# Two-layer transformer forward pass: attention, gated mixing and feed-forward blocks

A Trainium2 kernel in Tile, and a series of changes to it. Each change is traced through the code, then its result is given.

The kernel streams its weights in 128×1024 units through `Stream`: a DMA fills a `raw` tile, ScalarE writes a rounded `whi`, VectorE or GpSimd writes the remainder `wlo`, and three TensorE products per pair keep nearly full fp32 precision. `unit()` hands the units out strictly in the order in which `_layout` packs `parts`, splitting `ahead` = 2 units beyond the one asked for. Sums collect in 2 KiB PSUM banks from `bank()`, and activations and selected weights live in the 13 slots of `quads`. Python generators such as `work()`, `choose()` and `begin()` interleave products and top-k rounds with the head loop, and the framework derives semaphores and slot waits from the traced reads and writes. `out_ln` adds the last `TAIL` units to eight open banks, normalizes each 128-row chunk and transposes it for the next block.

## The inputs

The reference program's inputs, by name, type and shape:

~~~text
x: float32 [1, 512, 1024]
ln_g: float32 [2, 2, 1024]
ln_b: float32 [2, 2, 1024]
rel_bias: float32 [32, 8]
ev_w_in: float32 [1, 1024, 2768]
ev_w_uk: float32 [1, 8, 128, 64]
ev_w_uv: float32 [1, 8, 128, 64]
ev_b_f: float32 [1, 8]
ev_w_o: float32 [1, 1024, 1024]
od_w_in: float32 [1, 1024, 2560]
od_sgu_g: float32 [1, 8, 64]
od_sgu_w: float32 [1, 8, 128, 128]
od_sgu_b: float32 [1, 8, 128]
od_conv_w: float32 [1, 3, 512]
od_w_o: float32 [1, 1024, 1024]
ffn_w_up: float32 [2, 1024, 5632]
ffn_conv_w: float32 [2, 3, 5632]
ffn_w_down: float32 [2, 2816, 1024]
~~~

## The kernel

This version passes the check below.

~~~python
import math
from contextlib import ExitStack
import numpy as np
import concourse.bass as bass
import concourse.tile as tile
from concourse import mybir
F32 = mybir.dt.float32
FR = mybir.dt.float32r
AF = mybir.ActivationFunctionType
ALU = mybir.AluOpType
PSUM = bass.MemoryType.PSUM
AFTER = mybir.DependencyInfo(mybir.DependencyClass.NoSync, mybir.DependencyReason.DATA)
S = 512
D = 1024
NCH = 4
HD = 64
NH = 8
TOPK = 128
FF = 2816
NFF = FF // 128
ALPHA = float(4.0 ** 0.25)
EPS = 1e-5
BIG = 1e30
TAIL = 4
SEQ = "L4BT2SDV3"
POOL_CUT = range(10, 23)
S1, S2, S3, S4 = 4, 3, 1, 2
WARM = 7
def _f(ap):
    return ap.bitcast(F32)
dve = [None]
class Stream:
    def __init__(self, nc, src, raw, parts, ahead):
        self.nc, self.src, self.raw, self.parts = nc, src, raw, parts
        self.n = src.shape[0]
        self.ahead = ahead
        self.got = {}
        self.pending = {}
        self.loaded = 0
        self.split_to = 0
        self.hooks = {}
        self.big = {}
        self.on_pool = ()
    def load_to(self, n):
        while self.loaded < min(n, self.n):
            t = self.raw.tile([128, 1024], F32, name="raw")
            self.nc.sync.dma_start(t, self.src[self.loaded])
            self.pending[self.loaded] = t
            self.loaded += 1
    def _split(self, i):
        nc = self.nc
        self.load_to(i + 1)
        t = self.pending.pop(i)
        if i in self.hooks:
            self.hooks.pop(i)(t)
        if i in self.big:
            q = self.big.pop(i)()
            hi, lo = (q[:, 2 * j:2 * j + 2].rearrange("p a b -> p (a b)") for j in range(2))
        else:
            hi = self.parts.tile([128, 1024], FR, name="whi")
            lo = self.parts.tile([128, 1024], FR, name="wlo")
        nc.scalar.copy(hi, t)
        if i in self.on_pool:
            nc.gpsimd.tensor_tensor(out=lo, in0=t, in1=_f(hi), op=ALU.subtract)
        else:
            dve[0] = nc.vector.tensor_tensor(out=lo, in0=t, in1=_f(hi), op=ALU.subtract)
        self.got[i] = (hi, lo)
    def ready(self, n):
        while self.split_to < min(n, self.n):
            self._split(self.split_to)
            self.split_to += 1
    def get(self, i):
        while self.split_to < min(i + 1 + self.ahead, self.n):
            self._split(self.split_to)
            self.split_to += 1
        return self.got.pop(i)
def _body(ctx, tc, A):
    nc = tc.nc
    E = ctx.enter_context
    cst = E(tc.tile_pool(name="cst", bufs=1))
    quads = E(tc.tile_pool(name="quads", bufs=13))
    rawp = E(tc.tile_pool(name="rawp", bufs=3))
    wp = E(tc.tile_pool(name="wp", bufs=3))
    tmp = E(tc.tile_pool(name="tmp", bufs=8))
    sm = E(tc.tile_pool(name="sm", bufs=4))
    dr = E(tc.tile_pool(name="dr", bufs=1, space=bass.MemoryType.DRAM))
    ps5 = E(tc.tile_pool(name="ps5", bufs=5, space=PSUM))
    ps3 = ExitStack()
    tri = ps3.enter_context(tc.tile_pool(name="tri", bufs=1, space=PSUM))
    more = []
    turnus = [0]
    def bank():
        turnus[0] += 1
        pool = more[0] if more and turnus[0] % 8 >= 5 else ps5
        return pool.tile([128, 512], F32, name="bank")
    def temp():
        return tmp.tile([128, 512], F32, name="temp")
    def quad(dt=FR):
        return quads.tile([128, 4, 512], dt, name="quad")
    ws = Stream(nc, A["ws"], rawp, wp, 2)
    ws.on_pool = POOL_CUT
    base = [0]
    def unit():
        i = base[0]
        base[0] += 1
        return ws.get(i)
    FIRST = 2
    misc = quad()
    xq = [[quad(), quad()], [quad(), quad()]]
    nc.vector.memset(_f(misc[:, 0]), 0.0)
    w0 = [(rawp.tile([128, 1024], F32, name="raw"), wp.tile([128, 1024], FR, name="whi"),
           wp.tile([128, 1024], FR, name="wlo")) for _ in range(FIRST)]
    def load_w(u, hf):
        c = slice(hf * 512, hf * 512 + 512)
        raw, hi, lo = (t[:, c] for t in w0[u])
        nc.sync.dma_start(raw, A["ws"][u][:, c])
        nc.scalar.copy(hi, raw)
        nc.vector.tensor_tensor(out=lo, in0=raw, in1=_f(hi), op=ALU.subtract)
    def load_x(k):
        r = temp()
        nc.sync.dma_start(r, A["xT"][:, k])
        hi, lo = xq[0][k // 4][:, k % 4], xq[1][k // 4][:, k % 4]
        nc.scalar.copy(hi, r)
        nc.vector.tensor_tensor(out=lo, in0=r, in1=_f(hi), op=ALU.subtract)
    load_w(0, 0)
    load_x(0)
    load_w(1, 0)
    for k in (1, 2, 3):
        load_x(k)
    load_w(0, 1)
    load_x(4)
    load_w(1, 1)
    for k in (5, 6, 7):
        load_x(k)
    ws.loaded = ws.split_to = base[0] = FIRST
    ident = cst.tile([128, 128], F32)
    nc.gpsimd.memset(ident, 1.0)
    nc.gpsimd.affine_select(out=ident, in_=ident, pattern=[[-1, 128]], compare_op=ALU.is_equal,
                            fill=0.0, base=0, channel_multiplier=1)
    mhalf = cst.tile([128, 1], F32)
    nc.vector.memset(mhalf, -0.5)
    mhalf8 = cst.tile([128, 8], F32)
    nc.vector.memset(mhalf8, -0.5)
    bf = cst.tile([128, 1], F32)
    nc.gpsimd.dma_start(bf[64:72], A["b_f"])
    def mm3(out, a, b, first, last):
        nc.tensor.matmul(out, a[0], b[0], start=first, stop=False)
        nc.tensor.matmul(out, a[0], b[1], start=False, stop=False)
        return nc.tensor.matmul(out, a[1], b[0], start=False, stop=last)
    def mms(out, a, b, first, last):
        for i, (u, v) in enumerate(((a[0], b[0]), (a[0], b[1]), (a[1], b[0]))):
            nc.tensor.matmul(out, u, v, start=first and i == 0, stop=last and i == 2)
            yield
    def both(*runs):
        runs = list(runs)
        while runs:
            for r in list(runs):
                if next(r, "end") == "end":
                    runs.remove(r)
    def xk(xt, k, a=0, b=S):
        return xt[0][k // 4][:, k % 4, a:b], xt[1][k // 4][:, k % 4, a:b]
    def wk(w, a, b):
        return w[0][:, a:b], w[1][:, a:b]
    def half(w, xt, p, a, b):
        for k in range(8):
            m = mm3(p[:, a:b], wk(w, k * 128, k * 128 + 128), xk(xt, k, a, b), k == 0, k == 7)
        return m
    def proj(w, xt):
        p = bank()
        half(w, xt, p, 0, S)
        return p
    def proj_steps(w, xt, p):
        for k in range(8):
            yield from mms(p, wk(w, k * 128, k * 128 + 128), xk(xt, k), k == 0, k == 7)
    last_mm = [None]
    def proj_t(us, xt, n):
        p = bank()
        for k in range(8):
            o = (k % 2) * 512
            last_mm[0] = mm3(p, xk(xt, k, n * 128, n * 128 + 128), wk(us[k // 2], o, o + 512), k == 0, k == 7)
        return p
    def cut2(hi, lo, p, scale=1.0):
        if scale == 1.0:
            nc.scalar.copy(hi, p)
            dve[0] = nc.vector.tensor_tensor(out=lo, in0=p, in1=_f(hi), op=ALU.subtract)
        else:
            nc.scalar.mul(hi, p, scale)
            dve[0] = nc.vector.scalar_tensor_tensor(out=lo, in0=p, scalar=scale, in1=_f(hi),
                                           op0=ALU.mult, op1=ALU.subtract)
    def load_gb(l, i):
        q = quad(F32)
        for s, src in enumerate((A["ln_g"], A["ln_b"])):
            nc.gpsimd.dma_start(q[:, 2 * s:2 * s + 2].rearrange("p a b -> p (a b)"),
                                src[l, i].partition_broadcast(128))
        return [q[:, j] for j in range(4)]
    def load_res(src, n):
        r = []
        for hf in range(2):
            t = temp()
            nc.gpsimd.dma_start(t, src[n * 128:n * 128 + 128, hf * 512:hf * 512 + 512])
            r.append(t)
        return r
    def ln_chunk(n, ph, res, gb, dst):
        st = sm.tile([128, 2, 6], F32, name="st")
        mv = sm.tile([128, 2], F32, name="mv")
        ve = sm.tile([128, 1], F32, name="ve")
        rs = sm.tile([128, 1], F32, name="rs")
        for hf in range(2):
            nc.vector.scalar_tensor_tensor(out=res[hf], in0=res[hf], scalar=ALPHA, in1=ph[hf],
                                           op0=ALU.mult, op1=ALU.add)
            nc.vector.bn_stats(st[:, hf], res[hf])
        nc.vector.bn_aggr(mv, st)
        nc.vector.tensor_scalar(ve, mv[:, 1:2], EPS, None, op0=ALU.add)
        nc.gpsimd.tensor_tensor(out=rs, in0=ve, in1=mhalf, op=ALU.pow)
        for hf in range(2):
            r = res[hf]
            nc.vector.scalar_tensor_tensor(out=r, in0=r, scalar=mv[:, 0:1], in1=gb[hf],
                                           op0=ALU.subtract, op1=ALU.mult)
            if n < NCH - 1:
                nc.scalar.mul(r, r, rs)
                nc.gpsimd.tensor_tensor(out=r, in0=r, in1=gb[2 + hf], op=ALU.add)
            else:
                nc.vector.scalar_tensor_tensor(out=r, in0=r, scalar=rs, in1=gb[2 + hf],
                                               op0=ALU.mult, op1=ALU.add)
            nc.sync.dma_start(dst[n * 128:n * 128 + 128, hf * 512:hf * 512 + 512], r)
    def ln_turn(n, res, xt, after):
        for hf in range(2):
            r = res[hf]
            p = bank()
            for j in range(4):
                t = nc.tensor.transpose(p[:, j * 128:j * 128 + 128], r[:, j * 128:j * 128 + 128], ident)
                if j == 0 and after is not None:
                    tc.add_manual_dep(t.ins, after.ins.name, AFTER, reason="behind the products that hide the norm")
            c = slice(n * 128, n * 128 + 128)
            cut2(xt[0][hf][:, :, c], xt[1][hf][:, :, c], p.rearrange("p (a b) -> p a b", a=4))
    def out_ln(lhs, nk, res_src, l, i, dst, nbig, last=False, begun=None):
        head = nk - TAIL
        if begun is None:
            pb = [[None, None] for _ in range(NCH)]
            for hf in range(2):
                for n in range(NCH):
                    pb[n][hf] = bank()
            for k in range(head, nk + (0 if last else nbig)):
                ws.big[base[0] + k] = quad
            for k in range(head):
                w = unit()
                for hf in range(2):
                    for n in range(NCH):
                        mm3(pb[n][hf], lhs(k, n), wk(w, hf * 512, hf * 512 + 512), k == 0, False)
        else:
            pb, run = begun
        us = [unit() for _ in range(TAIL)]
        gb = load_gb(l, i)
        xt = None if last else [[quad(), quad()], [quad(), quad()]]
        rs = []
        for n in range(NCH):
            rs.append(load_res(res_src, n))
            while begun is not None and pb[min(n + 1, NCH - 1)][1] is None and next(run, "end") != "end":
                pass
            for hf in range(2):
                for k in range(head, nk):
                    m = mm3(pb[n][hf], lhs(k, n), wk(us[k - head], hf * 512, hf * 512 + 512),
                            k == 0, k == nk - 1)
                if not last and hf == 0 and n >= 2:
                    ln_turn(n - 2, rs[n - 2], xt, m)
            ln_chunk(n, pb[n], rs[n], gb, dst)
            if not last:
                ws.ready(base[0] + n + 1)
        late = None if last else [lambda m, n=n: ln_turn(n, rs[n], xt, m) for n in (2, 3)]
        return xt, late
    def ffn(l, xt, late, res_src, dst, last):
        cw = fcw[l]
        with tc.tile_pool(name=f"ffx{l}", bufs=2) as fx:
            hq = []
            def conv(p, j):
                t = temp()
                nc.scalar.mul(t, p, cw[:, j, 2:3])
                nc.vector.scalar_tensor_tensor(out=t[:, 1:], in0=p[:, :S - 1], scalar=cw[:, j, 1:2], in1=t[:, 1:],
                                               op0=ALU.mult, op1=ALU.add)
                nc.vector.scalar_tensor_tensor(out=t[:, 2:], in0=p[:, :S - 2], scalar=cw[:, j, 0:1], in1=t[:, 2:],
                                               op0=ALU.mult, op1=ALU.add)
                return t
            for i in range(NFF):
                if i % 2 == 0:
                    hq.append(quad() if len(hq) < 9 else fx.tile([128, 4, 512], FR, name="quadx"))
                q = hq[-1]
                if i < 2:
                    if i == 0:
                        first = []
                        for j in range(4):
                            w = unit()
                            p = bank()
                            m = half(w, xt, p, 0, 256)
                            first.append((w, p))
                            if j % 2 == 1:
                                late[j // 2](m)
                        for w, p in first:
                            half(w, xt, p, 256, 512)
                    pg, pv = first[2 * i][1], first[2 * i + 1][1]
                else:
                    pg = proj(unit(), xt)
                    pv = proj(unit(), xt)
                tg = conv(pg, i)
                nc.scalar.activation(tg, tg, AF.Silu)
                tv = conv(pv, NFF + i)
                nc.vector.tensor_tensor(out=tv, in0=tg, in1=tv, op=ALU.mult)
                hi, lo = q[:, i % 2], q[:, 2 + i % 2]
                nc.scalar.copy(hi, tv)
                nc.vector.tensor_tensor(out=lo, in0=tv, in1=_f(hi), op=ALU.subtract)
            def lhs(k, n):
                c = slice(n * 128, n * 128 + 128)
                return hq[k // 2][:, k % 2, c], hq[k // 2][:, 2 + k % 2, c]
            return out_ln(lhs, NFF, res_src, l, 1, dst, 4, last)
    x1 = dr.tile([S, D], F32, name="x1")
    x2 = dr.tile([S, D], F32, name="x2")
    x3 = dr.tile([S, D], F32, name="x3")
    with ExitStack() as m0:
        M = m0.enter_context
        mc = M(tc.tile_pool(name="mc", bufs=1))
        dp = M(tc.tile_pool(name="dp", bufs=3))
        ptp = M(tc.tile_pool(name="ptp", bufs=2))
        OFF = [0, 128, 384, 768]
        q = bank()
        for _ in range(WARM):
            nc.tensor.matmul(q, misc[:, 0, :128], misc[:, 0], start=True, stop=True)
        p0 = [bank() for _ in range(FIRST)]
        for k in range(8):
            for u in range(FIRST):
                a = 128 if u else 0
                w = w0[u][1:]
                mm3(p0[u][:, a:], wk(w, k * 128, k * 128 + 128), xk(xq, k, a), k == 0, k == 7)
        p = p0[0]
        cw = temp()
        nc.scalar.copy(cw, p)
        nc.scalar.copy(misc[0:64, 0], p[0:64])
        nc.vector.tensor_tensor(out=misc[0:64, 1], in0=p[0:64], in1=_f(misc[0:64, 0]), op=ALU.subtract)
        nc.scalar.copy(misc[64:128, 0], _f(misc[0:64, 0]))
        nc.vector.tensor_copy(misc[64:128, 1], _f(misc[0:64, 1]))
        z = temp()
        e = temp()
        one = temp()
        g = slice(64, 72)
        nc.scalar.activation(z[g], cw[g], AF.Identity, bias=bf[g])
        nc.vector.scalar_tensor_tensor(out=e[g], in0=z[g], scalar=-1.0, in1=z[g], op0=ALU.mult, op1=ALU.max)
        nc.scalar.activation(e[g], e[g], AF.Exp, scale=-1.0)
        nc.scalar.activation(e[g], e[g], AF.Ln, bias=1.0)
        nc.vector.scalar_tensor_tensor(out=z[g], in0=z[g], scalar=0.0, in1=e[g], op0=ALU.min, op1=ALU.subtract)
        nc.gpsimd.memset(one[g], 1.0)
        nc.vector.tensor_tensor_scan(out=cw[g], data0=one[g], data1=z[g], initial=0.0, op0=ALU.mult, op1=ALU.add)
        fk_d = dr.tile([NH, S], F32, name="fk_d")
        nc.gpsimd.dma_start(fk_d, cw[g])
        for k in range(6, 10):
            ws.big[k] = quad
        qi = [quad(), quad()]
        lt = slice(128, S)
        for m in range(4):
            if m < FIRST - 1:
                p = p0[1 + m]
            else:
                p = bank()
                half(unit(), xq, p, 128, S)
            for s, (a, b) in enumerate(((slice(0, 64), slice(64, 128)), (slice(64, 128), slice(0, 64)))):
                nc.scalar.mul(qi[s][a, m, lt], p[a, lt], float(HD ** -0.5))
                nc.vector.scalar_tensor_tensor(out=qi[s][b, m, lt], in0=p[a, lt], scalar=float(HD ** -0.5),
                                               in1=_f(qi[s][a, m, lt]), op0=ALU.mult, op1=ALU.subtract)
        p = proj(unit(), xq)
        cut2(misc[:, 2], misc[:, 3], p)
        c_hi, c_lo = misc[:, 2], misc[:, 3]
        p = bank()
        for n in range(NCH):
            nc.tensor.transpose(p[:, n * 128:n * 128 + 128], cw[:, n * 128:n * 128 + 128], ident)
        p3 = p.rearrange("p (a b) -> p a b", a=4)
        nfq = mc.tile([128, NCH, NH], F32)
        nc.scalar.mul(nfq, p3[:, :, 64:72], -1.0)
        wi = mc.tile([128, NCH, NH], F32)
        nc.scalar.mul(wi, p3[:, :, 96:104], float(NH ** -0.5))
        sel = [None] + [mc.tile([128, 128 * (j + 1)], F32, name=f"sel{j}") for j in (1, 2, 3)]
        def scores(j):
            n = 128 * (j + 1)
            for h in range(NH):
                c = slice(j * 128, j * 128 + 128)
                p = bank()
                for s in range(2):
                    nc.tensor.matmul(p[:, :n], qi[h % 2][:, h // 2, c], misc[:, s, :n], start=s == 0, stop=s == 1)
                t = temp()
                nc.scalar.activation(t[:, :n], p[:, :n], AF.Relu)
                s = wi[:, j, h:h + 1]
                if h == 0:
                    nc.vector.tensor_scalar(sel[j], t[:, :n], s, None, op0=ALU.mult)
                else:
                    nc.vector.scalar_tensor_tensor(out=sel[j], in0=t[:, :n], scalar=s, in1=sel[j],
                                                   op0=ALU.mult, op1=ALU.add)
            nc.gpsimd.affine_select(out=sel[j][:, n - 128:], in_=sel[j][:, n - 128:], pattern=[[-1, 128]],
                                    compare_op=ALU.is_ge, fill=-3e38, base=0, channel_multiplier=1)
        def choose():
            for j in (1, 2, 3):
                n = 128 * (j + 1)
                wk2 = temp()
                src = sel[j]
                for r in range(TOPK // 8):
                    m8 = sm.tile([128, 8], F32, name="m8")
                    m = nc.vector.max(out=m8, in_=src)
                    tc.add_manual_dep(m.ins, dve[0].ins.name, AFTER, reason="rounds keep pace with the products")
                    nc.vector.match_replace(out=wk2[:, :n], in_to_replace=m8, in_values=src, imm_value=-3.4e38)
                    src = wk2[:, :n]
                    yield
                nc.vector.tensor_tensor(out=sel[j], in0=wk2[:, :n], in1=sel[j], op=ALU.is_equal)
                nc.gpsimd.tensor_scalar(sel[j], sel[j], BIG, 0.0, op0=ALU.mult, op1=ALU.add)
        for j in (1, 2, 3):
            scores(j)
        oh = temp()
        nc.gpsimd.dma_start(oh[:32], A["onehot"])
        rb = mc.tile([32, NH], F32)
        nc.gpsimd.dma_start(rb, A["rel_bias"])
        p = bank()
        nc.tensor.matmul(p[:NH, :384], rb, oh[:32, :384], start=True, stop=True)
        t = temp()
        nc.scalar.mul(t[:NH, :384], p[:NH, :384], -1.0)
        tb_d = dr.tile([NH, 384], F32, name="tb_d")
        nc.gpsimd.dma_start(tb_d, t[:NH, :384])
        p = bank()
        nc.tensor.matmul(p[:, :NH], oh[:32, 384:512], rb, start=True, stop=True)
        far = mc.tile([128, NH], F32)
        nc.scalar.mul(far, p[:, :NH], -1.0)
        tp_d = dr.tile([NH, 128, 384], F32, name="tp_d")
        nc.gpsimd.dma_start(tp_d, tb_d[:, None, :].to_broadcast([NH, 128, 384]))
        T5 = mc.tile([128, NH, 256], F32)
        nc.gpsimd.dma_start(T5, bass.AP(tensor=tp_d.tensor, offset=tp_d.offset + 127,
                                      ap=[[383, 128], [128 * 384, NH], [1, 256]]))
        nc.gpsimd.affine_select(out=T5[:, :, 128:], in_=T5[:, :, 128:], pattern=[[0, NH], [-1, 128]],
                                compare_op=ALU.is_ge, fill=BIG, base=0, channel_multiplier=1)
        bg = choose()
        def step(n=1):
            for _ in range(n):
                next(bg, None)
        us = [unit() for _ in range(4)]
        vB = [quad(), quad()]
        for n in range(NCH):
            p = proj_t(us, xq, n)
            cut2(vB[0][:, n], vB[1][:, n], p)
            step(S1)
        made = {}
        finished = set()
        def pair_b(i):
            q = made[i] = quad()
            if i >= 1:
                ws.big[base[0] + 3] = quad
            for s, scale in ((0, -float(HD ** -0.5)), (2, 1.0)):
                w = unit()
                p = bank()
                for _ in proj_steps(w, xq, p):
                    yield
                cut2(q[:, s], q[:, s + 1], p, scale)
                if i < 2:
                    step(S2)
            finished.add(i)
        ukv = []
        vA = []
        def pair_a(i):
            if i == 0:
                step(100)
            if i == 0:
                ukv.append(unit())
                vA.extend([quad(), quad()])
                for n in range(NCH):
                    p = bank()
                    c = slice(n * 128, n * 128 + 128)
                    mm3(p, (c_hi[:, c], c_lo[:, c]), wk(ukv[0], 512, 1024), True, True)
                    cut2(vA[0][:, n], vA[1][:, n], p)
                    yield
            q = made[4 + i] = quad()
            p = bank()
            mm3(p, wk(ukv[0], i * 128, i * 128 + 128), (c_hi, c_lo), True, True)
            cut2(q[:, 2], q[:, 3], p)
            yield
            w = unit()
            p = bank()
            yield from proj_steps(w, xq, p)
            cut2(q[:, 0], q[:, 1], p, -float(HD ** -0.5))
            finished.add(4 + i)
        fks = []
        def load_fk(h):
            if h < NH:
                fks.append(temp())
                nc.sync.dma_start(fks[-1], fk_d[h].partition_broadcast(128))
        load_fk(0)
        load_fk(1)
        def bias_b(h):
            d = dp.tile([128, 1280], F32, name="d")
            fk = fks.pop(0)
            for j in range(NCH):
                n = 128 * (j + 1)
                o = OFF[j]
                nc.gpsimd.tensor_scalar(d[:, o:o + n], fk[:, :n], 1.0, nfq[:, j, h:h + 1],
                                        op0=ALU.mult, op1=ALU.add)
                nc.gpsimd.affine_select(out=d[:, o + n - 128:o + n], in_=d[:, o + n - 128:o + n],
                                        pattern=[[-1, 128]], compare_op=ALU.is_ge, fill=BIG, base=0,
                                        channel_multiplier=1)
            load_fk(h + 2)
            return d
        def bias_a(h):
            d = dp.tile([128, 1280], F32, name="d")
            nc.gpsimd.tensor_copy(d[:, :128], T5[:, h, 128:])
            for j in (1, 2, 3):
                n = 128 * (j + 1)
                o = OFF[j]
                nc.gpsimd.tensor_tensor(out=d[:, o + n - 256:o + n], in0=sel[j][:, n - 256:], in1=T5[:, h],
                                        op=ALU.add)
                if j > 1:
                    nc.gpsimd.tensor_scalar(d[:, o:o + n - 256], sel[j][:, :n - 256], 1.0, far[:, h:h + 1],
                                            op0=ALU.mult, op1=ALU.add)
            return d
        oq = []
        def dslice(d, j):
            return d[:, OFF[j]:OFF[j] + 128 * (j + 1)]
        st_ = {}
        biases = {}
        def bias(h):
            if h < 16:
                biases[h] = (bias_b if h < 8 else bias_a)(h % 8)
        def logits(h):
            q = made[h // 2]
            d = biases.pop(h)
            r = slice(64 * (h % 2), 64 * (h % 2) + 64)
            b01, b2, b3 = bank(), bank(), bank()
            lg = [b01[:, :128], b01[:, 128:384], b2[:, :384], b3]
            def run(j):
                n = 128 * (j + 1)
                c = slice(j * 128, j * 128 + 128)
                return mms(lg[j], (q[r, 0, c], q[r, 1, c]), (q[r, 2, :n], q[r, 3, :n]), True, True)
            both(run(0), run(2))
            both(run(1), run(3))
            st_[h] = (d, lg)
        rd_d = dr.tile([8, 2 * NCH, 128], F32, name="rd_d")
        rds = {}
        def soft(h):
            d, lg = st_[h]
            mn = sm.tile([128, 4], F32, name="mn")
            den = sm.tile([128, 4], F32, name="den")
            for j in range(NCH):
                dj = dslice(d, j)
                dve[0] = nc.vector.tensor_tensor_reduce(out=dj, in0=lg[j], in1=dj, scale=1.0, scalar=3e38,
                                               op0=ALU.add, op1=ALU.min, accum_out=mn[:, j:j + 1])
                nc.scalar.activation(dj, dj, AF.Exp, bias=mn[:, j:j + 1], scale=-1.0, accum_out=den[:, j:j + 1])
            st_[h] = (d, den)
        def soft2(h):
            d, den = st_[h]
            if h % 2 == 0:
                rds[h // 2] = sm.tile([128, 8], F32, name="rd")
            o = 4 * (h % 2)
            nc.vector.reciprocal(rds[h // 2][:, o:o + 4], den)
        PO = [0, 512, 896, 1152]
        def turn(h):
            d = st_[h][0]
            p = tri.tile([128, 1536], F32, name="tri")
            for i in range(NCH):
                for j in range(i, NCH):
                    o = PO[i] + (j - i) * 128
                    nc.tensor.transpose(p[:, o:o + 128], d[:, OFF[j] + i * 128:OFF[j] + i * 128 + 128], ident)
                    fill(1)
            if h % 2 == 1:
                nc.tensor.transpose(p[:8, 1280:1408], rds.pop(h // 2), ident)
                row = temp()[:8, :128]
                nc.scalar.copy(row, p[:8, 1280:1408])
                nc.scalar.dma_start(rd_d[h // 2], row)
            pt = ptp.tile([128, 2, 1280], FR, name="pt")
            cut2(pt[:, 0], pt[:, 1], p[:, :1280])
            st_[h] = pt
        oq = []
        ot = {}
        def values(h):
            pt = st_.pop(h)
            if h % 4 == 0:
                oq.append(quad())
            i = h // 2
            v = vB if h < 8 else vA
            b0 = 64 * (h % 2)
            r = slice(b0, b0 + 64)
            p = bank()
            m = b0 + 64
            hv = h % 8
            if h % 2 == 0:
                ot[i] = [temp()]
            t = ot[i][0]
            def run(k):
                f = slice(64 * hv - b0, 64 * hv + 64)
                c = slice(PO[k], PO[k] + 512 - 128 * k)
                return mms(p[:m, k * 128:], (v[0][:, k, f], v[1][:, k, f]), (pt[:, 0, c], pt[:, 1, c]),
                           k == 0, k == 2)
            both(run(0), run(3))
            both(run(1))
            both(run(2))
            nc.scalar.copy(t[r], p[r])
            if h % 2 == 1:
                rb = temp()
                for e in range(2):
                    nc.sync.dma_start(rb[64 * e:64 * e + 64], rd_d[i, 4 * e:4 * e + 4].rearrange(
                        "a b -> (a b)").partition_broadcast(64))
                ot[i].append(rb)
        def divide(i):
            t, rb = ot.pop(i)
            q = oq[i // 2]
            o = (q[:, i % 2], q[:, 2 + i % 2])
            eng = nc.gpsimd if i < 4 else nc.vector
            eng.tensor_tensor(out=t, in0=t, in1=rb, op=ALU.mult)
            nc.scalar.copy(o[0], t)
            eng.tensor_tensor(out=o[1], in0=t, in1=_f(o[0]), op=ALU.subtract)
        def work():
            for i in range(2, 4):
                yield from pair_b(i)
            for i in range(4):
                yield from pair_a(i)
        def lhs(k, n):
            c = slice(n * 128, n * 128 + 128)
            return oq[k // 2][:, k % 2, c], oq[k // 2][:, 2 + k % 2, c]
        pb = [[None, None] for _ in range(NCH)]
        def begin():
            us = [unit() for _ in range(4)]
            for n in range(NCH):
                for hf in range(2):
                    p = bank()
                    for k in range(4):
                        yield from mms(p, lhs(k, n), wk(us[k], hf * 512, hf * 512 + 512), k == 0, False)
                    pb[n][hf] = p
        begun = begin()
        for k in range(26, 33):
            ws.big[k] = quad
        for i in range(2):
            for _ in pair_b(i):
                pass
        todo = work()
        def fill(n):
            for _ in range(n):
                next(todo, None)
        bias(0)
        for h in range(20):
            for c in SEQ:
                if c == "L" and h < 16:
                    while h // 2 not in finished and next(todo, "end") != "end":
                        pass
                    logits(h)
                    if h == 15:
                        for _ in todo:
                            pass
                        todo = begun
                elif c == "B":
                    bias(h + 1)
                elif c == "D" and h >= 4 and h % 2 == 0:
                    divide(h // 2 - 2)
                elif c == "S" and h < 16:
                    soft(h)
                    step(S3)
                    soft2(h)
                    step(S4)
                elif c == "T" and 1 <= h <= 16:
                    turn(h - 1)
                elif c == "V" and 2 <= h <= 17:
                    values(h - 2)
                elif c.isdigit():
                    fill(int(c))
        ps3.close()
        more.append(ps3.enter_context(tc.tile_pool(name="ps3", bufs=3, space=PSUM)))
        fcw = [None, None]
        for l in range(2):
            fcw[l] = cst.tile([128, 2 * NFF, 3], F32, name=f"fcw{l}")
            nc.gpsimd.dma_start(fcw[l], A["fcw"][l])
        xt, late = out_ln(lhs, 8, A["x"], 0, 0, x1, 2, begun=(pb, begun))
    xt, late = ffn(0, xt, late, x1, x2, False)
    with ExitStack() as m1:
        M = m1.enter_context
        mc = M(tc.tile_pool(name="mc1", bufs=1))
        vp = M(tc.tile_pool(name="vp", bufs=2))
        sg = mc.tile([128, 512], F32)
        nc.gpsimd.dma_start(sg, A["sgu_g"].partition_broadcast(128))
        sb = mc.tile([128, NH], F32)
        nc.gpsimd.dma_start(sb, A["sgu_b"])
        ocw = mc.tile([128, 4, 3], F32)
        nc.gpsimd.dma_start(ocw, A["ocw"])
        def mask_w(t):
            nc.gpsimd.affine_select(out=t, in_=t, pattern=[[0, 8], [1, 128]], compare_op=ALU.is_ge,
                                    fill=0.0, base=0, channel_multiplier=-1)
        ws.hooks[base[0] + 8] = mask_w
        us = [unit() for _ in range(4)]
        vq = [quad(), quad()]
        for n in range(NCH):
            p = proj_t(us, xt, n)
            if n < 2:
                late[n](last_mm[0])
            t = vp.tile([128, 8, HD], F32, name="vt")
            nc.scalar.activation(t.rearrange("p a b -> p (a b)"), p, AF.Gelu_apprx_tanh)
            st = sm.tile([128, 8, 6], F32, name="st8")
            mv = sm.tile([128, 8, 2], F32, name="mv8")
            ve = sm.tile([128, 8], F32, name="ve8")
            for gi in range(8):
                nc.vector.bn_stats(st[:, gi], t[:, gi])
                nc.vector.bn_aggr(mv[:, gi], st[:, gi])
            nc.vector.tensor_scalar(ve, mv[:, :, 1], EPS, None, op0=ALU.add)
            nc.gpsimd.tensor_tensor(out=ve, in0=ve, in1=mhalf8, op=ALU.pow)
            for gi in range(8):
                nc.vector.tensor_scalar(t[:, gi], t[:, gi], mv[:, gi, 0:1], ve[:, gi:gi + 1],
                                        op0=ALU.subtract, op1=ALU.mult)
            t = t.rearrange("p a b -> p (a b)")
            nc.vector.tensor_tensor(out=t, in0=t, in1=sg, op=ALU.mult)
            nc.scalar.copy(vq[0][:, n], t)
            nc.vector.tensor_tensor(out=vq[1][:, n], in0=t, in1=_f(vq[0][:, n]), op=ALU.subtract)
        us = [unit() for _ in range(4)]
        uq = quad(F32)
        for n in range(NCH):
            p = proj_t(us, xt, n)
            nc.scalar.activation(uq[:, n], p, AF.Gelu_apprx_tanh)
        w = unit()
        for gp in range(4):
            p = bank()
            for j in range(2):
                gi = 2 * gp + j
                f = slice(gi * HD, gi * HD + HD)
                mm3(p[:, j * 256:j * 256 + 256], wk(w, gi * 128, gi * 128 + 128),
                    (vq[0][:, :, f], vq[1][:, :, f]), True, True)
            for j in range(2):
                gi = 2 * gp + j
                f = slice(gi * HD, gi * HD + HD)
                nc.vector.scalar_tensor_tensor(
                    out=uq[:, :, f], in0=p[:, j * 256:j * 256 + 256].rearrange("p (a b) -> p a b", a=4),
                    scalar=sb[:, gi:gi + 1], in1=uq[:, :, f], op0=ALU.add, op1=ALU.mult)
        oq = [quad() for _ in range(4)]
        for ft in range(4):
            p = bank()
            for n in range(NCH):
                nc.tensor.transpose(p[:, n * 128:n * 128 + 128], uq[:, n, ft * 128:ft * 128 + 128], ident)
            cut2(oq[ft // 2][:, ft % 2], oq[ft // 2][:, 2 + ft % 2], p)
        for i in range(4):
            pz = proj(unit(), xt)
            y = temp()
            nc.scalar.copy(y, pz)
            pc = proj(unit(), xt)
            nc.vector.tensor_tensor(out=y, in0=pc, in1=y, op=ALU.mult)
            t = temp()
            nc.scalar.mul(t, y, ocw[:, i, 2:3])
            for dlt in (1, 2):
                nc.vector.scalar_tensor_tensor(out=t[:, dlt:], in0=y[:, :S - dlt], scalar=ocw[:, i, 2 - dlt:3 - dlt],
                                               in1=t[:, dlt:], op0=ALU.mult, op1=ALU.add)
            pb = proj(unit(), xt)
            nc.vector.tensor_tensor(out=t, in0=pb, in1=t, op=ALU.mult)
            q = oq[2 + i // 2]
            hi, lo = q[:, i % 2], q[:, 2 + i % 2]
            nc.scalar.copy(hi, t)
            nc.vector.tensor_tensor(out=lo, in0=t, in1=_f(hi), op=ALU.subtract)
        def lhs(k, n):
            c = slice(n * 128, n * 128 + 128)
            return oq[k // 2][:, k % 2, c], oq[k // 2][:, 2 + k % 2, c]
        xt, late = out_ln(lhs, 8, x2, 1, 0, x3, 2)
    ffn(1, xt, late, x3, A["out"], True)
    ps3.close()
def _fm(w):
    m = w.shape[1] // 128
    return w.reshape(8, 128, m, 128).transpose(2, 1, 0, 3).reshape(m, 128, 1024)
def _tm(w):
    return w.reshape(4, 2, 128, 512).transpose(0, 2, 1, 3).reshape(4, 128, 1024)
def _layout(I):
    f = {}
    ev, od = I["ev_w_in"][0], I["od_w_in"][0]
    o = np.cumsum([0, 512, 128, 512, 64, 8, 512, 512, 512, 8])
    q_a, c_kv, q_i, k_i, w_i, q_b, k_b, v_b, f_i = [ev[:, o[i]:o[i + 1]] for i in range(9)]
    zero = np.zeros((1024, 24), np.float32)
    u, v, g_b, g_c, z = [od[:, 512 * i:512 * i + 512] for i in range(5)]
    q_b, k_b, q_a, z, g_c, g_b = [_fm(t) for t in (q_b, k_b, q_a, z, g_c, g_b)]
    w_uk = I["ev_w_uk"][0].transpose(1, 0, 2).reshape(128, 512)
    w_uv = I["ev_w_uv"][0].transpose(1, 0, 2).reshape(128, 512)
    sgu = I["od_sgu_w"][0].transpose(2, 0, 1).reshape(1, 128, 1024)
    parts = [_fm(np.concatenate([k_i, f_i, zero, w_i, zero], 1)), _fm(q_i), _fm(c_kv), _tm(v_b)]
    for i in range(4):
        parts += [q_b[i:i + 1], k_b[i:i + 1]]
    parts += [np.concatenate([w_uk, w_uv], 1)[None], q_a]
    wo = I["ev_w_o"][0].reshape(8, 128, 1024)
    parts += [wo[4:], wo[:4]]
    def ffn(l):
        up = _fm(I["ffn_w_up"][l])
        n = NFF
        inter = np.stack([up[:n], up[n:]], 1).reshape(2 * n, 128, 1024)
        return [inter, I["ffn_w_down"][l].reshape(n, 128, 1024)]
    parts += ffn(0)
    parts += [_tm(v), _tm(u), sgu]
    for i in range(4):
        parts += [z[i:i + 1], g_c[i:i + 1], g_b[i:i + 1]]
    parts += [I["od_w_o"][0].reshape(8, 128, 1024)]
    parts += ffn(1)
    f["ws"] = np.concatenate(parts, 0)
    x = I["x"][0]
    f["x"] = x
    f["xT"] = x.T.reshape(8, 128, S).transpose(1, 0, 2)
    f["ln_g"], f["ln_b"] = I["ln_g"], I["ln_b"]
    f["rel_bias"] = I["rel_bias"]
    f["b_f"] = I["ev_b_f"][0].reshape(NH, 1)
    f["fcw"] = I["ffn_conv_w"].reshape(2, 3, 2 * NFF, 128).transpose(0, 3, 2, 1)
    f["ocw"] = I["od_conv_w"][0].reshape(3, 4, 128).transpose(2, 1, 0)
    f["sgu_g"] = I["od_sgu_g"][0].reshape(512)
    f["sgu_b"] = I["od_sgu_b"][0].T
    oh = np.zeros((32, 512), np.float32)
    for i in range(384):
        n = max(255 - i, 0)
        b = n if n < 16 else min(31, 16 + int(np.log(np.float32(n) / np.float32(16)) / np.float32(math.log(8.0))
                                              * np.float32(16)))
        oh[b, i] = 1.0
    oh[31, 384:] = 1.0
    f["onehot"] = oh
    return {k: np.ascontiguousarray(v, dtype=np.float32) for k, v in f.items()}
def kernel(**inputs):
    import concourse.bacc as _bacc
    from concourse.bass_utils import run_bass_kernel_spmd as _run
    host = _layout({k: np.asarray(v) for k, v in inputs.items()})
    nc = _bacc.Bacc("TRN2", target_bir_lowering=False, num_devices=1)
    arrays, A = {}, {}
    for k, a in host.items():
        arrays[f"in_{k}_dram"] = a
        A[k] = nc.dram_tensor(f"in_{k}_dram", a.shape, mybir.dt.from_np(a.dtype), kind="ExternalInput").ap()
    A["out"] = nc.dram_tensor("out_0_dram", (S, D), F32, kind="ExternalOutput").ap()
    with tile.TileContext(nc, schedule_with_timeline_sim=True) as tc:
        with ExitStack() as ctx:
            _body(ctx, tc, A)
    r = _run(nc, [arrays], core_ids=[0])
    return np.asarray(r.results[0]["out_0_dram"]).reshape(1, S, D)
~~~

## The check

Each version is built for the chip and then run in the instruction-level simulator with its race detector on. The run must end, and the outputs must be finite and agree with the reference within bounds. A version can fail by a data race (a PSUM bank conflict among them), a semaphore race, a deadlock, NaN or inf, wrong values, a read of memory that it has not written, or a refusal by the build. The simulator fills memory that was never written with NaN and refuses most reads of bytes that still belong to an earlier tile. Tile gives a tile its slot at its first write; tiles of one tag take their slots in the order in which the code first writes them, while other ready work may be reordered; a deadlock over slots is found when the kernel is built.

## Change 1, to the kernel above

~~~diff
--- before.py
+++ after.py
@@ -23,9 +23,9 @@
 BIG = 1e30
 TAIL = 4
 SEQ = "L4BT2SDV3"
-POOL_CUT = range(10, 23)
+POOL_CUT = range(12, 23)
 S1, S2, S3, S4 = 4, 3, 1, 2
-WARM = 7
+WARM, WARM2 = 7, 5
 def _f(ap):
     return ap.bitcast(F32)
 dve = [None]
@@ -86,8 +86,7 @@
     dr = E(tc.tile_pool(name="dr", bufs=1, space=bass.MemoryType.DRAM))
     ps5 = E(tc.tile_pool(name="ps5", bufs=5, space=PSUM))
     ps3 = ExitStack()
-    tri = ps3.enter_context(tc.tile_pool(name="tri", bufs=1, space=PSUM))
-    more = []
+    more = [ps3.enter_context(tc.tile_pool(name="ps3", bufs=3, space=PSUM))]
     turnus = [0]
     def bank():
         turnus[0] += 1
@@ -143,13 +142,16 @@
     nc.vector.memset(mhalf8, -0.5)
     bf = cst.tile([128, 1], F32)
     nc.gpsimd.dma_start(bf[64:72], A["b_f"])
-    def mm3(out, a, b, first, last):
-        nc.tensor.matmul(out, a[0], b[0], start=first, stop=False)
+    last_mm = [None]
+    def mm3(out, a, b, first, last, after=None):
+        m = nc.tensor.matmul(out, a[0], b[0], start=first, stop=False)
+        if after is not None:
+            tc.add_manual_dep(m.ins, after.ins.name, AFTER, reason="behind the other half of the sum")
         nc.tensor.matmul(out, a[0], b[1], start=False, stop=False)
         return nc.tensor.matmul(out, a[1], b[0], start=False, stop=last)
     def mms(out, a, b, first, last):
         for i, (u, v) in enumerate(((a[0], b[0]), (a[0], b[1]), (a[1], b[0]))):
-            nc.tensor.matmul(out, u, v, start=first and i == 0, stop=last and i == 2)
+            last_mm[0] = nc.tensor.matmul(out, u, v, start=first and i == 0, stop=last and i == 2)
             yield
     def both(*runs):
         runs = list(runs)
@@ -632,6 +634,9 @@
         def fill(n):
             for _ in range(n):
                 next(todo, None)
+        ps3.close()
+        more.clear()
+        tri = ps3.enter_context(tc.tile_pool(name="tri", bufs=1, space=PSUM))
         bias(0)
         for h in range(20):
             for c in SEQ:
@@ -660,6 +665,7 @@
                     fill(int(c))
         ps3.close()
         more.append(ps3.enter_context(tc.tile_pool(name="ps3", bufs=3, space=PSUM)))
+        turnus[0] = 4
         fcw = [None, None]
         for l in range(2):
             fcw[l] = cst.tile([128, 2 * NFF, 3], F32, name=f"fcw{l}")
@@ -723,15 +729,15 @@
                     out=uq[:, :, f], in0=p[:, j * 256:j * 256 + 256].rearrange("p (a b) -> p a b", a=4),
                     scalar=sb[:, gi:gi + 1], in1=uq[:, :, f], op0=ALU.add, op1=ALU.mult)
         oq = [quad() for _ in range(4)]
-        for ft in range(4):
+        for i in range(4):
+            pz = proj(unit(), xt)
+            y = temp()
+            nc.scalar.copy(y, pz)
+            ft = i
             p = bank()
             for n in range(NCH):
                 nc.tensor.transpose(p[:, n * 128:n * 128 + 128], uq[:, n, ft * 128:ft * 128 + 128], ident)
             cut2(oq[ft // 2][:, ft % 2], oq[ft // 2][:, 2 + ft % 2], p)
-        for i in range(4):
-            pz = proj(unit(), xt)
-            y = temp()
-            nc.scalar.copy(y, pz)
             pc = proj(unit(), xt)
             nc.vector.tensor_tensor(out=y, in0=pc, in1=y, op=ALU.mult)
             t = temp()
@@ -767,8 +773,8 @@
     w_uk = I["ev_w_uk"][0].transpose(1, 0, 2).reshape(128, 512)
     w_uv = I["ev_w_uv"][0].transpose(1, 0, 2).reshape(128, 512)
     sgu = I["od_sgu_w"][0].transpose(2, 0, 1).reshape(1, 128, 1024)
-    parts = [_fm(np.concatenate([k_i, f_i, zero, w_i, zero], 1)), _fm(q_i), _fm(c_kv), _tm(v_b)]
-    for i in range(4):
+    parts = [_fm(np.concatenate([k_i, f_i, zero, w_i, zero], 1)), _fm(q_i), _fm(c_kv), q_b[:1], k_b[:1], _tm(v_b)]
+    for i in range(1, 4):
         parts += [q_b[i:i + 1], k_b[i:i + 1]]
     parts += [np.concatenate([w_uk, w_uv], 1)[None], q_a]
     wo = I["ev_w_o"][0].reshape(8, 128, 1024)
~~~

The change reorders the units that `_layout` packs into `ws`, lends `bank()` a `ps3` pool until `tri` is opened before the head loop, sets `turnus[0]` to 4 afterwards and interleaves the `uq` transposes with the `z` projections. Two things are to be checked: whether the order of `parts` matches the order of the `unit()` calls, and whether no `ps3` bank is still needed once `tri` takes its space.

`_layout` numbers the units by `parts`: 0 holds `k_i`, `f_i` and `w_i`, 1–4 `q_i`, 5 `c_kv`, then 6 `q_b[:1]`, 7 `k_b[:1]` and 8–11 `_tm(v_b)`. The kernel draws 0–4 in the opening, 5 in `proj(unit(), xq)`, and then `us = [unit() for _ in range(4)]` takes 6–9 for `vB`. `pair_b(0)` follows with 10 and 11. So `proj_t` multiplies by `q_b`, `k_b` and the first two chunks of `v_b`, and `pair_b(0)` builds queries and keys from the last two chunks. From unit 12 on the two orders agree.

`ps3.close()` stands behind the loop that exhausts `pair_b(0)` and `pair_b(1)`. `work()` and `begin()` have not been advanced there and `choose()` asks for no bank, so no later line names a lent bank. `tri` takes 1536 fp32 per partition, 6 KiB, which is the three 2 KiB banks given back.

Every unit has the same shape, so nothing refuses the exchange. `values` reads a false `vB` for heads 0–7, and the error travels through `x1` to the output.

Verdict: it gives wrong values.

Result: the version gave wrong values.

~~~text
output 0 (1, 512, 1024): relative error 1.937e-01 (under 2e-2 is asked for); farthest at (0, 0, 944): 1.379112958908081 for 2.6801280975341797
~~~

## Change 2, to the kernel above

~~~diff
--- before.py
+++ after.py
@@ -23,9 +23,9 @@
 BIG = 1e30
 TAIL = 4
 SEQ = "L4BT2SDV3"
-POOL_CUT = range(10, 23)
+POOL_CUT = tuple(range(12, 23)) + (97, 98, 99)
 S1, S2, S3, S4 = 4, 3, 1, 2
-WARM = 7
+WARM, WARM2 = 7, 5
 def _f(ap):
     return ap.bitcast(F32)
 dve = [None]
@@ -320,6 +320,10 @@
         dp = M(tc.tile_pool(name="dp", bufs=3))
         ptp = M(tc.tile_pool(name="ptp", bufs=2))
         OFF = [0, 128, 384, 768]
+        oh = temp()
+        nc.gpsimd.dma_start(oh[:32], A["onehot"])
+        rb = mc.tile([32, NH], F32)
+        nc.gpsimd.dma_start(rb, A["rel_bias"])
         q = bank()
         for _ in range(WARM):
             nc.tensor.matmul(q, misc[:, 0, :128], misc[:, 0], start=True, stop=True)
@@ -329,6 +333,20 @@
                 a = 128 if u else 0
                 w = w0[u][1:]
                 mm3(p0[u][:, a:], wk(w, k * 128, k * 128 + 128), xk(xq, k, a), k == 0, k == 7)
+                if k == 0 and u == 0:
+                    for _ in range(WARM2):
+                        nc.tensor.matmul(q, misc[:, 0, :128], misc[:, 0], start=True, stop=True)
+            if k == 6:
+                p = bank()
+                nc.tensor.matmul(p[:NH, :384], rb, oh[:32, :384], start=True, stop=True)
+                t = temp()
+                nc.vector.tensor_scalar(t[:NH, :384], p[:NH, :384], -1.0, None, op0=ALU.mult)
+                tb_d = dr.tile([NH, 384], F32, name="tb_d")
+                nc.gpsimd.dma_start(tb_d, t[:NH, :384])
+                p = bank()
+                nc.tensor.matmul(p[:, :NH], oh[:32, 384:512], rb, start=True, stop=True)
+                far = mc.tile([128, NH], F32)
+                nc.vector.tensor_scalar(far, p[:, :NH], -1.0, None, op0=ALU.mult)
         p = p0[0]
         cw = temp()
         nc.scalar.copy(cw, p)
@@ -406,41 +424,12 @@
                     yield
                 nc.vector.tensor_tensor(out=sel[j], in0=wk2[:, :n], in1=sel[j], op=ALU.is_equal)
                 nc.gpsimd.tensor_scalar(sel[j], sel[j], BIG, 0.0, op0=ALU.mult, op1=ALU.add)
-        for j in (1, 2, 3):
-            scores(j)
-        oh = temp()
-        nc.gpsimd.dma_start(oh[:32], A["onehot"])
-        rb = mc.tile([32, NH], F32)
-        nc.gpsimd.dma_start(rb, A["rel_bias"])
-        p = bank()
-        nc.tensor.matmul(p[:NH, :384], rb, oh[:32, :384], start=True, stop=True)
-        t = temp()
-        nc.scalar.mul(t[:NH, :384], p[:NH, :384], -1.0)
-        tb_d = dr.tile([NH, 384], F32, name="tb_d")
-        nc.gpsimd.dma_start(tb_d, t[:NH, :384])
-        p = bank()
-        nc.tensor.matmul(p[:, :NH], oh[:32, 384:512], rb, start=True, stop=True)
-        far = mc.tile([128, NH], F32)
-        nc.scalar.mul(far, p[:, :NH], -1.0)
-        tp_d = dr.tile([NH, 128, 384], F32, name="tp_d")
-        nc.gpsimd.dma_start(tp_d, tb_d[:, None, :].to_broadcast([NH, 128, 384]))
-        T5 = mc.tile([128, NH, 256], F32)
-        nc.gpsimd.dma_start(T5, bass.AP(tensor=tp_d.tensor, offset=tp_d.offset + 127,
-                                      ap=[[383, 128], [128 * 384, NH], [1, 256]]))
-        nc.gpsimd.affine_select(out=T5[:, :, 128:], in_=T5[:, :, 128:], pattern=[[0, NH], [-1, 128]],
-                                compare_op=ALU.is_ge, fill=BIG, base=0, channel_multiplier=1)
-        bg = choose()
+        made = {}
+        finished = set()
+        bg = iter(())
         def step(n=1):
             for _ in range(n):
                 next(bg, None)
-        us = [unit() for _ in range(4)]
-        vB = [quad(), quad()]
-        for n in range(NCH):
-            p = proj_t(us, xq, n)
-            cut2(vB[0][:, n], vB[1][:, n], p)
-            step(S1)
-        made = {}
-        finished = set()
         def pair_b(i):
             q = made[i] = quad()
             if i >= 1:
@@ -453,7 +442,29 @@
                 cut2(q[:, s], q[:, s + 1], p, scale)
                 if i < 2:
                     step(S2)
+                yield
             finished.add(i)
+        pair0 = pair_b(0)
+        for _ in range(25):
+            next(pair0)
+        for j in (1, 2, 3):
+            scores(j)
+        tp_d = dr.tile([NH, 128, 384], F32, name="tp_d")
+        nc.gpsimd.dma_start(tp_d, tb_d[:, None, :].to_broadcast([NH, 128, 384]))
+        T5 = mc.tile([128, NH, 256], F32)
+        nc.gpsimd.dma_start(T5, bass.AP(tensor=tp_d.tensor, offset=tp_d.offset + 127,
+                                      ap=[[383, 128], [128 * 384, NH], [1, 256]]))
+        nc.gpsimd.affine_select(out=T5[:, :, 128:], in_=T5[:, :, 128:], pattern=[[0, NH], [-1, 128]],
+                                compare_op=ALU.is_ge, fill=BIG, base=0, channel_multiplier=1)
+        bg = choose()
+        for _ in pair0:
+            pass
+        us = [unit() for _ in range(4)]
+        vB = [quad(), quad()]
+        for n in range(NCH):
+            p = proj_t(us, xq, n)
+            cut2(vB[0][:, n], vB[1][:, n], p)
+            step(S1)
         ukv = []
         vA = []
         def pair_a(i):
@@ -625,9 +636,8 @@
         begun = begin()
         for k in range(26, 33):
             ws.big[k] = quad
-        for i in range(2):
-            for _ in pair_b(i):
-                pass
+        for _ in pair_b(1):
+            pass
         todo = work()
         def fill(n):
             for _ in range(n):
@@ -723,15 +733,15 @@
                     out=uq[:, :, f], in0=p[:, j * 256:j * 256 + 256].rearrange("p (a b) -> p a b", a=4),
                     scalar=sb[:, gi:gi + 1], in1=uq[:, :, f], op0=ALU.add, op1=ALU.mult)
         oq = [quad() for _ in range(4)]
-        for ft in range(4):
+        for i in range(4):
+            pz = proj(unit(), xt)
+            y = temp()
+            nc.scalar.copy(y, pz)
+            ft = i
             p = bank()
             for n in range(NCH):
                 nc.tensor.transpose(p[:, n * 128:n * 128 + 128], uq[:, n, ft * 128:ft * 128 + 128], ident)
             cut2(oq[ft // 2][:, ft % 2], oq[ft // 2][:, 2 + ft % 2], p)
-        for i in range(4):
-            pz = proj(unit(), xt)
-            y = temp()
-            nc.scalar.copy(y, pz)
             pc = proj(unit(), xt)
             nc.vector.tensor_tensor(out=y, in0=pc, in1=y, op=ALU.mult)
             t = temp()
@@ -767,8 +777,8 @@
     w_uk = I["ev_w_uk"][0].transpose(1, 0, 2).reshape(128, 512)
     w_uv = I["ev_w_uv"][0].transpose(1, 0, 2).reshape(128, 512)
     sgu = I["od_sgu_w"][0].transpose(2, 0, 1).reshape(1, 128, 1024)
-    parts = [_fm(np.concatenate([k_i, f_i, zero, w_i, zero], 1)), _fm(q_i), _fm(c_kv), _tm(v_b)]
-    for i in range(4):
+    parts = [_fm(np.concatenate([k_i, f_i, zero, w_i, zero], 1)), _fm(q_i), _fm(c_kv), q_b[:1], k_b[:1], _tm(v_b)]
+    for i in range(1, 4):
         parts += [q_b[i:i + 1], k_b[i:i + 1]]
     parts += [np.concatenate([w_uk, w_uv], 1)[None], q_a]
     wo = I["ev_w_o"][0].reshape(8, 128, 1024)
~~~

The change moves the relative-bias products into the opening projections, runs `pair_b(0)` around `scores` ahead of the `vB` projections, repacks `ws` to suit and interleaves the `uq` transposes with the `z` projections. Two things are to be checked: whether the order of `parts` matches that of the `unit()` calls, and whether `wp` and the `ws.big` range 6–9 leave slots for the four units held for `vB`.

After unit 5 for `c_kv`, `for _ in range(25): next(pair0)` draws unit 6: `proj_steps` yields 24 times and the new `yield` behind `cut2` is the twenty-fifth. `scores` draws nothing, `for _ in pair0` draws 7, `us` draws 8–11 and `pair_b(1)` draws 12 and 13. `parts` places `q_b[:1]` at 6, `k_b[:1]` at 7, `_tm(v_b)` at 8–11 and the second pair at 12 and 13, so each product reads its own weight.

`ws.big` sends 6–9 to `quads`; 10 and 11 take two of the three `wp` slots and 12 the third. Unit 13, split ahead, waits for the `vB` products to free 10 and 11, and those products need only 8–11. In `quads`, `misc`, `xq`, `qi`, units 6–9, `made[0]` and `vB` are 1+4+2+4+1+2 = 14 tiles for 13 slots. Unit 6 is last read before `made[0]` is first written, so its slot is back for `vB[1]`, the fourteenth.

The products at `k == 6` take two banks beside `q` and `p0`, exactly the five of `ps5`.

Verdict: it passes the check.

Result: the version passed the check.

## Change 3, on top of change 2

~~~diff
--- before.py
+++ after.py
@@ -23,7 +23,7 @@
 BIG = 1e30
 TAIL = 4
 SEQ = "L4BT2SDV3"
-POOL_CUT = tuple(range(12, 23)) + (97, 98, 99)
+POOL_CUT = range(12, 23)
 S1, S2, S3, S4 = 4, 3, 1, 2
 WARM, WARM2 = 7, 5
 def _f(ap):
@@ -86,8 +86,7 @@
     dr = E(tc.tile_pool(name="dr", bufs=1, space=bass.MemoryType.DRAM))
     ps5 = E(tc.tile_pool(name="ps5", bufs=5, space=PSUM))
     ps3 = ExitStack()
-    tri = ps3.enter_context(tc.tile_pool(name="tri", bufs=1, space=PSUM))
-    more = []
+    more = [ps3.enter_context(tc.tile_pool(name="ps3", bufs=3, space=PSUM))]
     turnus = [0]
     def bank():
         turnus[0] += 1
@@ -249,14 +248,14 @@
                         mm3(pb[n][hf], lhs(k, n), wk(w, hf * 512, hf * 512 + 512), k == 0, False)
         else:
             pb, run = begun
+            for _ in run:
+                pass
         us = [unit() for _ in range(TAIL)]
         gb = load_gb(l, i)
         xt = None if last else [[quad(), quad()], [quad(), quad()]]
         rs = []
         for n in range(NCH):
             rs.append(load_res(res_src, n))
-            while begun is not None and pb[min(n + 1, NCH - 1)][1] is None and next(run, "end") != "end":
-                pass
             for hf in range(2):
                 for k in range(head, nk):
                     m = mm3(pb[n][hf], lhs(k, n), wk(us[k - head], hf * 512, hf * 512 + 512),
@@ -367,7 +366,7 @@
         nc.vector.tensor_tensor_scan(out=cw[g], data0=one[g], data1=z[g], initial=0.0, op0=ALU.mult, op1=ALU.add)
         fk_d = dr.tile([NH, S], F32, name="fk_d")
         nc.gpsimd.dma_start(fk_d, cw[g])
-        for k in range(6, 10):
+        for k in range(8, 12):
             ws.big[k] = quad
         qi = [quad(), quad()]
         lt = slice(128, S)
@@ -396,6 +395,7 @@
         def scores(j):
             n = 128 * (j + 1)
             for h in range(NH):
+                next(pair0, None)
                 c = slice(j * 128, j * 128 + 128)
                 p = bank()
                 for s in range(2):
@@ -642,6 +642,9 @@
         def fill(n):
             for _ in range(n):
                 next(todo, None)
+        ps3.close()
+        more.clear()
+        tri = ps3.enter_context(tc.tile_pool(name="tri", bufs=1, space=PSUM))
         bias(0)
         for h in range(20):
             for c in SEQ:
~~~

The change lends `bank()` a `ps3` pool until `tri` opens, advances `pair0` inside `scores`, shifts a `ws.big` range to 8–11 and makes `out_ln` trace all of `begun` before its tail. Two things are to be checked: whether every `ps3` bank is finished with when `tri` takes its space, and whether the banks for all of `pb` can be obtained when `run` is drained first.

`ps3.close()` stands after `pair_b(1)` is exhausted. The bank of the `pair0` key product stays open through the 24 `next(pair0, None)` calls in `scores`, one per product, and is read by `cut2` in `for _ in pair0`. `work()` and `begin()` have not been advanced and `choose()` asks for no bank. Hence no later line uses a lent bank, and `tri`, three banks wide, waits only for readers already traced.

In the head loop `begin()` receives 19+19+9+9+9 = 65 `next` calls at 12 per bank. Five banks are complete and `pb[2][1]` is begun, all from `ps5`. Draining `run` makes `bank()` calls 129 and 130; the remainders 1 and 2 choose `ps5` again. Eight banks share five slots.

They need not be held together. The tail of `n` = 0 reads `pb[0]`, `oq` and units 27–30, and no edge ties it to later banks. `ln_chunk` for 0 then frees two slots, for `pb[2][1]` and `pb[3][0]`, and `ln_chunk` for 1 frees the slot of `pb[3][1]`. Each bank is obtained before its own tail. The range 8–11 fits `quads` as well: `vB[1]` is the fourteenth tile there, and `qi` returns after `scores`, before `vB` is written.

Verdict: it passes the check.

Result: the version passed the check.

## Change 4, on top of change 3

~~~diff
--- before.py
+++ after.py
@@ -142,13 +142,16 @@
     nc.vector.memset(mhalf8, -0.5)
     bf = cst.tile([128, 1], F32)
     nc.gpsimd.dma_start(bf[64:72], A["b_f"])
-    def mm3(out, a, b, first, last):
-        nc.tensor.matmul(out, a[0], b[0], start=first, stop=False)
+    last_mm = [None]
+    def mm3(out, a, b, first, last, after=None):
+        m = nc.tensor.matmul(out, a[0], b[0], start=first, stop=False)
+        if after is not None:
+            tc.add_manual_dep(m.ins, after.ins.name, AFTER, reason="behind the other half of the sum")
         nc.tensor.matmul(out, a[0], b[1], start=False, stop=False)
         return nc.tensor.matmul(out, a[1], b[0], start=False, stop=last)
     def mms(out, a, b, first, last):
         for i, (u, v) in enumerate(((a[0], b[0]), (a[0], b[1]), (a[1], b[0]))):
-            nc.tensor.matmul(out, u, v, start=first and i == 0, stop=last and i == 2)
+            last_mm[0] = nc.tensor.matmul(out, u, v, start=first and i == 0, stop=last and i == 2)
             yield
     def both(*runs):
         runs = list(runs)
@@ -171,7 +174,6 @@
     def proj_steps(w, xt, p):
         for k in range(8):
             yield from mms(p, wk(w, k * 128, k * 128 + 128), xk(xt, k), k == 0, k == 7)
-    last_mm = [None]
     def proj_t(us, xt, n):
         p = bank()
         for k in range(8):
@@ -234,6 +236,7 @@
             cut2(xt[0][hf][:, :, c], xt[1][hf][:, :, c], p.rearrange("p (a b) -> p a b", a=4))
     def out_ln(lhs, nk, res_src, l, i, dst, nbig, last=False, begun=None):
         head = nk - TAIL
+        done = None
         if begun is None:
             pb = [[None, None] for _ in range(NCH)]
             for hf in range(2):
@@ -250,8 +253,11 @@
             pb, run = begun
             for _ in run:
                 pass
+            done = last_mm[0]
         us = [unit() for _ in range(TAIL)]
         gb = load_gb(l, i)
+        if not last:
+            ws.ready(base[0] + nbig + 2)
         xt = None if last else [[quad(), quad()], [quad(), quad()]]
         rs = []
         for n in range(NCH):
@@ -259,7 +265,7 @@
             for hf in range(2):
                 for k in range(head, nk):
                     m = mm3(pb[n][hf], lhs(k, n), wk(us[k - head], hf * 512, hf * 512 + 512),
-                            k == 0, k == nk - 1)
+                            k == 0, k == nk - 1, done)
                 if not last and hf == 0 and n >= 2:
                     ln_turn(n - 2, rs[n - 2], xt, m)
             ln_chunk(n, pb[n], rs[n], gb, dst)
~~~

The change adds a manual dependency that places the tail products of `out_ln` behind the last product of `begun`, and splits upcoming weight units through `ws.ready` before the new `xt` quads. Two things are to be checked: whether the early splits fit the slots of `quads` and `wp`, and whether `turnus` spreads the eight `pb` banks so that all are held in `ps5` and `ps3` before any tail product.

`begin()` holds units 23, 24 and 25 in all three `wp` slots until the products of its last bank; unit 26 lies in `quads`. `get(30)` has split through 32, so `ws.ready(35)` adds only 33 and 34, whose `whi` tiles wait for those slots. No tail product reads them, so this wait alone harms nothing.

`bank()` is called 42 times before the head loop, then 48 times in `logits`, 16 in `values`, 16 in `work()` and 6 in `begin()`: 128. With `more` empty, `pb[0][0]` to `pb[2][0]` fill the five slots of `ps5` and `pb[2][1]` is sixth. Draining `run` makes calls 129 and 130, remainders 1 and 2, so `pb[3][0]` and `pb[3][1]` queue in `ps5` behind it.

`done` is the last product into `pb[3][1]`. Every tail `mm3` stands behind `done`; `done` needs `pb[2][1]` to get a slot first; a slot returns only when `ln_chunk` reads one of the five held banks, `pb[0]` first; that needs the tail into that bank. The circle is closed. Units 23–25 are never freed, `whi` of 33 never starts, and the `raw` tiles of 33–35 fill `rawp`.

Verdict: it deadlocks.

Result: the version deadlocked.

~~~text
DeadlockException: Deadlock detected!
Tile whi_2656 (needed by I-2658, InstTensorCopy from kernel.py::62) is waiting for a slot of tag 'whi' (without tag= or offset=, a tile's tag is its name) of pool 'wp' (bufs=3); all of that tag's slots are held by whi_1873, whi_2029, whi_2402.
Tile raw_2986 (needed by I-2987, InstDMACopy from kernel.py::47) is waiting for a slot of tag 'raw' (without tag= or offset=, a tile's tag is its name) of pool 'rawp' (bufs=3); all of that tag's slots are held by raw_2654, raw_2660, raw_2955.
Tile bank_2584 (needed by I-2585, InstMatmult from kernel.py::154) is waiting for a slot of tag 'bank' (without tag= or offset=, a tile's tag is its name) of pool 'ps5' (bufs=5); all of that tag's slots are held by bank_2421, bank_2444, bank_2492, bank_2538, bank_2568.
[cut]
~~~

## Change 5, on top of change 3

~~~diff
--- before.py
+++ after.py
@@ -142,13 +142,16 @@
     nc.vector.memset(mhalf8, -0.5)
     bf = cst.tile([128, 1], F32)
     nc.gpsimd.dma_start(bf[64:72], A["b_f"])
-    def mm3(out, a, b, first, last):
-        nc.tensor.matmul(out, a[0], b[0], start=first, stop=False)
+    last_mm = [None]
+    def mm3(out, a, b, first, last, after=None):
+        m = nc.tensor.matmul(out, a[0], b[0], start=first, stop=False)
+        if after is not None:
+            tc.add_manual_dep(m.ins, after.ins.name, AFTER, reason="behind the other half of the sum")
         nc.tensor.matmul(out, a[0], b[1], start=False, stop=False)
         return nc.tensor.matmul(out, a[1], b[0], start=False, stop=last)
     def mms(out, a, b, first, last):
         for i, (u, v) in enumerate(((a[0], b[0]), (a[0], b[1]), (a[1], b[0]))):
-            nc.tensor.matmul(out, u, v, start=first and i == 0, stop=last and i == 2)
+            last_mm[0] = nc.tensor.matmul(out, u, v, start=first and i == 0, stop=last and i == 2)
             yield
     def both(*runs):
         runs = list(runs)
@@ -171,7 +174,6 @@
     def proj_steps(w, xt, p):
         for k in range(8):
             yield from mms(p, wk(w, k * 128, k * 128 + 128), xk(xt, k), k == 0, k == 7)
-    last_mm = [None]
     def proj_t(us, xt, n):
         p = bank()
         for k in range(8):
@@ -234,6 +236,7 @@
             cut2(xt[0][hf][:, :, c], xt[1][hf][:, :, c], p.rearrange("p (a b) -> p a b", a=4))
     def out_ln(lhs, nk, res_src, l, i, dst, nbig, last=False, begun=None):
         head = nk - TAIL
+        done = None
         if begun is None:
             pb = [[None, None] for _ in range(NCH)]
             for hf in range(2):
@@ -250,8 +253,11 @@
             pb, run = begun
             for _ in run:
                 pass
+            done = last_mm[0]
         us = [unit() for _ in range(TAIL)]
         gb = load_gb(l, i)
+        if not last:
+            ws.ready(base[0] + nbig + 2)
         xt = None if last else [[quad(), quad()], [quad(), quad()]]
         rs = []
         for n in range(NCH):
@@ -259,7 +265,7 @@
             for hf in range(2):
                 for k in range(head, nk):
                     m = mm3(pb[n][hf], lhs(k, n), wk(us[k - head], hf * 512, hf * 512 + 512),
-                            k == 0, k == nk - 1)
+                            k == 0, k == nk - 1, done)
                 if not last and hf == 0 and n >= 2:
                     ln_turn(n - 2, rs[n - 2], xt, m)
             ln_chunk(n, pb[n], rs[n], gb, dst)
@@ -673,6 +679,7 @@
                     fill(int(c))
         ps3.close()
         more.append(ps3.enter_context(tc.tile_pool(name="ps3", bufs=3, space=PSUM)))
+        turnus[0] = 4
         fcw = [None, None]
         for l in range(2):
             fcw[l] = cst.tile([128, 2 * NFF, 3], F32, name=f"fcw{l}")
@@ -736,15 +743,15 @@
                     out=uq[:, :, f], in0=p[:, j * 256:j * 256 + 256].rearrange("p (a b) -> p a b", a=4),
                     scalar=sb[:, gi:gi + 1], in1=uq[:, :, f], op0=ALU.add, op1=ALU.mult)
         oq = [quad() for _ in range(4)]
+        for ft in range(4):
+            p = bank()
+            for n in range(NCH):
+                nc.tensor.transpose(p[:, n * 128:n * 128 + 128], uq[:, n, ft * 128:ft * 128 + 128], ident)
+            cut2(oq[ft // 2][:, ft % 2], oq[ft // 2][:, 2 + ft % 2], p)
         for i in range(4):
             pz = proj(unit(), xt)
             y = temp()
             nc.scalar.copy(y, pz)
-            ft = i
-            p = bank()
-            for n in range(NCH):
-                nc.tensor.transpose(p[:, n * 128:n * 128 + 128], uq[:, n, ft * 128:ft * 128 + 128], ident)
-            cut2(oq[ft // 2][:, ft % 2], oq[ft // 2][:, 2 + ft % 2], p)
             pc = proj(unit(), xt)
             nc.vector.tensor_tensor(out=y, in0=pc, in1=y, op=ALU.mult)
             t = temp()
@@ -780,8 +787,8 @@
     w_uk = I["ev_w_uk"][0].transpose(1, 0, 2).reshape(128, 512)
     w_uv = I["ev_w_uv"][0].transpose(1, 0, 2).reshape(128, 512)
     sgu = I["od_sgu_w"][0].transpose(2, 0, 1).reshape(1, 128, 1024)
-    parts = [_fm(np.concatenate([k_i, f_i, zero, w_i, zero], 1)), _fm(q_i), _fm(c_kv), q_b[:1], k_b[:1], _tm(v_b)]
-    for i in range(1, 4):
+    parts = [_fm(np.concatenate([k_i, f_i, zero, w_i, zero], 1)), _fm(q_i), _fm(c_kv), _tm(v_b)]
+    for i in range(4):
         parts += [q_b[i:i + 1], k_b[i:i + 1]]
     parts += [np.concatenate([w_uk, w_uv], 1)[None], q_a]
     wo = I["ev_w_o"][0].reshape(8, 128, 1024)
~~~

The change puts the tail products of `out_ln` behind `begun`, calls `ws.ready` earlier, sets `turnus[0]` to 4, gathers the `uq` transposes into their own loop and packs `_tm(v_b)` ahead of every `q_b` and `k_b` unit. Two things are to be checked: whether all eight `pb` banks fit in `ps5` and `ps3` together, and whether `pair_b(0)` and the `vB` projections draw their own weights from `unit()`.

The head loop gives `begin()` 65 `next` calls at 12 per bank, so six `pb` banks are asked of `ps5`, and the sixth, `pb[2][1]`, waits behind five held slots. `turnus[0] = 4` puts `pb[3][0]` and `pb[3][1]` into `ps3`. All eight are not held together, but `done`, the last product into `pb[3][1]`, does not need `pb[2][1]`. The tail of `n` = 0 can follow it, and `ln_chunk` then frees two `ps5` slots.

`parts` now holds `_tm(v_b)` at units 6–9, `q_b` pair 0 at 10 and `k_b` pair 0 at 11. The calls keep the order of the version it starts from: `pair0` draws 6 before `scores` and 7 inside it, and `us` draws 8–11 afterwards. So `made[0]` gets queries from the first chunk of `v_b` and keys from the second. `proj_t` forms `vB` from chunks three and four, then from `q_b` and `k_b`. `pair_b(1)` draws 12 and 13, which match.

The shapes are equal, so the build accepts it. Heads 0 and 1 have false logits, heads 0–7 false values, and both reach the output.

Verdict: it gives wrong values.

Result: the version gave wrong values.

~~~text
output 0 (1, 512, 1024): relative error 1.932e-01 (under 2e-2 is asked for); farthest at (0, 1, 203): 0.39536869525909424 for 1.580700159072876
~~~
